# Finer interleaving of the first-norm modulation with the early ada chunks and the v projection

A Trainium2 kernel in raw Bass, reviewed for correctness before it was run.

## The reference

~~~python
import functools
import jax, jax.numpy as jnp
from jax import lax
import numpy as np
D_MODEL = 1024
BATCH = 1
SEQ = 128
DEPTH = 1
DEC_BATCH = 1
DEC_SEQ = 256
PAST_LEN = 128
GRID_W = 64
H_A = 8
DH_A = 64
D_A = H_A * DH_A
WIN_H_MAX = 8
WIN_W = 16
KEY_BLOCK_W = 2 * WIN_W
D_CONV = 512
CONV_W = 3
H_C = 4
DK_C = 128
DV_C = 128
D_CK = H_C * DK_C
D_CV = H_C * DV_C
CHUNK = 16
N_EXPERTS = 64
N_GROUPS = 8
EXPERTS_PER_GROUP = N_EXPERTS // N_GROUPS
TOPK_GROUPS = 4
TOP_K = 8
D_EXPERT = 256
D_SHARED = 256
ROUTED_SCALE = 2.5
N_MOD = 6
EPS = 1e-6
NEG_BIG = -1e30
LOG_FLOOR = 1e-30
SPLIT_SIZES = (D_A, D_A, D_A, D_CONV, D_CONV, D_CONV, D_CK, D_CK, D_CK, D_CV, D_CV, D_MODEL, D_MODEL, D_MODEL)
D_IN = 3 * D_A + 3 * D_CONV + 3 * D_CK + 2 * D_CV + 3 * D_MODEL
kernel_name = 'hybrid_diffusion_na_conv_hgrn2_moe_step'
def rmsnorm(x, g):
    xf = x.astype(jnp.float32)
    y = xf * lax.rsqrt(jnp.mean(xf * xf, axis=-1, keepdims=True) + EPS)
    return (y * g.astype(jnp.float32)).astype(x.dtype)
def lower_bounds(p):
    sm = jax.nn.softmax(p.astype(jnp.float32), axis=0)
    return jnp.cumsum(sm, axis=0) - sm[0:1]
def ctx_attention(q, k, v):
    bsz, t, h, dh = q.shape
    s = jnp.einsum('bqhd,bkhd->bhqk', q, k).astype(jnp.float32) * (dh ** -0.5)
    p = jax.nn.softmax(s, axis=-1).astype(v.dtype)
    return jnp.einsum('bhqk,bkhd->bqhd', p, v).reshape(bsz, t, h * dh)
def na_latent(q, k, v, ck, cv, rpb_l):
    bsz, t, h, dh = q.shape
    rows = t // GRID_W
    kh = min(WIN_H_MAX, rows)
    nbw = GRID_W // WIN_W
    r = np.arange(rows)
    row_idx = np.clip(r - kh // 2, 0, rows - kh)[:, None] + np.arange(kh)[None, :]
    cols = np.arange(GRID_W)
    col_start = np.clip(cols - WIN_W // 2, 0, GRID_W - WIN_W)
    blk_start = np.minimum(col_start[::WIN_W], GRID_W - KEY_BLOCK_W)
    col_idx = blk_start[:, None] + np.arange(KEY_BLOCK_W)[None, :]
    q_cols = cols.reshape(nbw, WIN_W)
    q_start = col_start.reshape(nbw, WIN_W)
    kc = col_idx[:, None, :]
    valid = (kc >= q_start[:, :, None]) & (kc < q_start[:, :, None] + WIN_W)
    dc_idx = np.clip(kc - q_cols[:, :, None] + WIN_W - 1, 0, 2 * WIN_W - 2)
    dr_idx = row_idx - r[:, None] + WIN_H_MAX - 1
    bias = rpb_l[:, dr_idx[:, None, None, :, None], dc_idx[None, :, :, None, :]]
    bias = jnp.where(valid[None, None, :, :, None, :], bias.astype(jnp.float32), NEG_BIG)
    bias = bias.transpose(1, 2, 0, 3, 4, 5).reshape(rows, nbw, h, WIN_W, kh * KEY_BLOCK_W)
    ri = row_idx[:, None, :, None]
    ci = col_idx[None, :, None, :]
    kg = k.reshape(bsz, rows, GRID_W, h, dh)
    vg = v.reshape(bsz, rows, GRID_W, h, dh)
    n_lat = kh * KEY_BLOCK_W
    k_blk = kg[:, ri, ci].reshape(bsz, rows, nbw, n_lat, h, dh)
    v_blk = vg[:, ri, ci].reshape(bsz, rows, nbw, n_lat, h, dh)
    qb = q.reshape(bsz, rows, nbw, WIN_W, h, dh)
    scale = dh ** -0.5
    s_lat = jnp.einsum('brjqhd,brjnhd->brjhqn', qb, k_blk).astype(jnp.float32) * scale + bias
    s_ctx = jnp.einsum('brjqhd,bchd->brjhqc', qb, ck).astype(jnp.float32) * scale
    p = jax.nn.softmax(jnp.concatenate([s_lat, s_ctx], axis=-1), axis=-1).astype(v.dtype)
    o = (jnp.einsum('brjhqn,brjnhd->brjqhd', p[..., :n_lat], v_blk)
         + jnp.einsum('brjhqc,bchd->brjqhd', p[..., n_lat:], cv))
    return o.reshape(bsz, t, h * dh)
def conv_branch(u, gb, gc, w):
    z = gc * u
    zp = jnp.pad(z, ((0, 0), (1, 1), (0, 0)))
    y = w[0] * zp[:, :-2] + w[1] * zp[:, 1:-1] + w[2] * zp[:, 2:]
    return gb * y
def gla_chunk(q, k, v, logf, s0):
    bsz, t, h, dk = q.shape
    dv = v.shape[-1]
    n = t // CHUNK
    def blk(a):
        return a.reshape(bsz, n, CHUNK, h, a.shape[-1]).transpose(0, 3, 1, 2, 4)
    q, k, v, logf = blk(q), blk(k), blk(v), blk(logf)
    b = jnp.cumsum(logf, axis=3)
    causal = np.tril(np.ones((CHUNK, CHUNK), dtype=bool))
    diff = b[:, :, :, :, None, :] - b[:, :, :, None, :, :]
    decay = jnp.exp(jnp.where(causal[:, :, None], diff, NEG_BIG))
    attn = jnp.einsum('bhntd,bhnsd,bhntsd->bhnts', q, k, decay)
    o_intra = jnp.einsum('bhnts,bhnsv->bhntv', attn, v)
    b_last = b[:, :, :, -1:, :]
    kv = jnp.einsum('bhnsd,bhnsv->bhndv', k * jnp.exp(b_last - b), v)
    chunk_decay = jnp.exp(b_last[:, :, :, 0, :])
    def step(s, inp):
        dec, kv_n = inp
        return dec[..., None] * s + kv_n, s
    s_final, s_prev = lax.scan(step, s0, (jnp.moveaxis(chunk_decay, 2, 0), jnp.moveaxis(kv, 2, 0)))
    o_inter = jnp.einsum('bhntd,nbhdv->bhntv', q * jnp.exp(b), s_prev)
    o = (o_intra + o_inter).transpose(0, 2, 3, 1, 4).reshape(bsz, t, h, dv)
    return o, s_final
def hgrn_branch(q, zf, zb, i, og, lb_f, lb_b, norm_g, s0f, s0b):
    bsz, t, _ = q.shape
    f32 = jnp.float32
    qh = q.astype(f32).reshape(bsz, t, H_C, DK_C)
    vh = i.astype(f32).reshape(bsz, t, H_C, DV_C)
    def gates(z, lb):
        z = z.astype(f32).reshape(bsz, t, H_C, DK_C)
        lb = lb.reshape(H_C, DK_C)
        logf = jnp.logaddexp(jnp.log1p(-lb) + jax.nn.log_sigmoid(z), jnp.log(jnp.maximum(lb, LOG_FLOOR)))
        key = (1.0 - lb) * jax.nn.sigmoid(-z)
        return logf, key
    lf_f, k_f = gates(zf, lb_f)
    lf_b, k_b = gates(zb, lb_b)
    o_f, s_f = gla_chunk(qh, k_f, vh, lf_f, s0f)
    rev = lambda a: jnp.flip(a, axis=1)
    o_b, s_b = gla_chunk(rev(qh), rev(k_b), rev(vh), rev(lf_b), s0b)
    o = o_f + rev(o_b)
    o = o * lax.rsqrt(jnp.mean(o * o, axis=-1, keepdims=True) + EPS) * norm_g.astype(f32).reshape(H_C, DV_C)
    o = o.reshape(bsz, t, D_CV) * jax.nn.silu(og.astype(f32))
    return o.astype(q.dtype), s_f, s_b
def moe(x, lp):
    n_tok = x.shape[0]
    s = jax.nn.sigmoid((x @ lp['w_router']).astype(jnp.float32))
    sel = s + lp['b_router'].astype(jnp.float32)
    grp_score = lax.top_k(sel.reshape(n_tok, N_GROUPS, EXPERTS_PER_GROUP), 2)[0].sum(-1)
    _, gidx = lax.top_k(grp_score, TOPK_GROUPS)
    gmask = jax.nn.one_hot(gidx, N_GROUPS, dtype=jnp.float32).sum(-2) > 0
    emask = jnp.repeat(gmask, EXPERTS_PER_GROUP, axis=-1)
    _, eidx = lax.top_k(jnp.where(emask, sel, NEG_BIG), TOP_K)
    w = jnp.take_along_axis(s, eidx, axis=-1)
    w = w / jnp.sum(w, axis=-1, keepdims=True) * ROUTED_SCALE
    combine = jnp.einsum('nk,nke->ne', w, jax.nn.one_hot(eidx, N_EXPERTS, dtype=jnp.float32)).astype(x.dtype)
    hg = jnp.einsum('nd,edf->nef', x, lp['w_gate'])
    hu = jnp.einsum('nd,edf->nef', x, lp['w_up'])
    hid = jax.nn.silu(hg) * hu * combine[:, :, None]
    y = jnp.einsum('nef,efd->nd', hid, lp['w_down'])
    sh = (jax.nn.silu(x @ lp['w_sh_gate']) * (x @ lp['w_sh_up'])) @ lp['w_sh_down']
    return y + sh
def trunk_layer(h, ada, lp, attend, s0f, s0b):
    bsz, t, _ = h.shape
    sh1, sc1, g1, sh2, sc2, g2 = jnp.split(ada, N_MOD, axis=-1)
    n = rmsnorm(h, lp['norm1_g']) * (1 + sc1) + sh1
    split_idx = np.cumsum(SPLIT_SIZES)[:-1].tolist()
    (qa, ka, va, u, gb, gc, qc, zf, zb, ic, oc, ga, gbr, gcr) = jnp.split(n @ lp['w_in'], split_idx, axis=-1)
    heads = lambda a: a.reshape(bsz, t, H_A, DH_A)
    ka, va = heads(ka), heads(va)
    o_a = attend(heads(qa), ka, va)
    o_b = conv_branch(u, gb, gc, lp['w_conv'])
    o_c, s_f, s_b = hgrn_branch(qc, zf, zb, ic, oc, lp['lb_f'], lp['lb_b'], lp['hgrn_g'], s0f, s0b)
    mix = (jax.nn.sigmoid(ga) * (o_a @ lp['w_br_a'])
           + jax.nn.sigmoid(gbr) * (o_b @ lp['w_br_b'])
           + jax.nn.sigmoid(gcr) * (o_c @ lp['w_br_c'])) @ lp['w_out']
    h = h + g1 * mix
    n2 = rmsnorm(h, lp['norm2_g']) * (1 + sc2) + sh2
    y = moe(n2.reshape(bsz * t, D_MODEL), lp).reshape(bsz, t, D_MODEL)
    h = h + g2 * y
    return h, ka, va, s_f, s_b
def setup_inputs(seed: int = 0) -> dict:
    key = jax.random.key(seed)
    ks = jax.random.split(key, 32)
    f32 = jnp.float32
    nrm = lambda kk, shape, sc: jax.random.normal(kk, shape, f32) * sc
    D = D_MODEL
    return {
        'x_prompt': nrm(ks[0], (BATCH, SEQ, D), 1.0),
        'x_sample': nrm(ks[1], (DEC_BATCH, DEC_SEQ, D), 1.0),
        'cache_k': nrm(ks[2], (DEC_BATCH, DEPTH, PAST_LEN, H_A, DH_A), 1.0),
        'cache_v': nrm(ks[3], (DEC_BATCH, DEPTH, PAST_LEN, H_A, DH_A), 1.0),
        'state_hgrn': nrm(ks[4], (DEC_BATCH, DEPTH, 2, H_C, DK_C, DV_C), 0.5),
        'c': nrm(ks[5], (DEC_BATCH, D), 1.0),
        'c_ctx': nrm(ks[6], (D,), 1.0),
        'norm1_g': 1.0 + nrm(ks[7], (DEPTH, D), 0.01),
        'norm2_g': 1.0 + nrm(ks[8], (DEPTH, D), 0.01),
        'w_ada': nrm(ks[9], (DEPTH, D, N_MOD * D), 0.3 * D ** -0.5),
        'b_ada': nrm(ks[10], (DEPTH, N_MOD * D), 0.01),
        'w_in': nrm(ks[11], (DEPTH, D, D_IN), D ** -0.5),
        'rpb': nrm(ks[12], (DEPTH, H_A, 2 * WIN_H_MAX - 1, 2 * WIN_W - 1), 0.1),
        'w_conv': nrm(ks[13], (DEPTH, CONV_W, D_CONV), CONV_W ** -0.5),
        'lb_fwd': nrm(ks[14], (DEPTH, D_CK), 0.1),
        'lb_bwd': nrm(ks[15], (DEPTH, D_CK), 0.1),
        'hgrn_norm_g': 1.0 + nrm(ks[16], (DEPTH, D_CV), 0.01),
        'w_br_a': nrm(ks[17], (DEPTH, D_A, D), D_A ** -0.5),
        'w_br_b': nrm(ks[18], (DEPTH, D_CONV, D), D_CONV ** -0.5),
        'w_br_c': nrm(ks[19], (DEPTH, D_CV, D), D_CV ** -0.5),
        'w_out': nrm(ks[20], (DEPTH, D, D), D ** -0.5),
        'w_router': nrm(ks[21], (DEPTH, D, N_EXPERTS), D ** -0.5),
        'b_router': nrm(ks[22], (DEPTH, N_EXPERTS), 0.01),
        'w_gate': nrm(ks[23], (DEPTH, N_EXPERTS, D, D_EXPERT), D ** -0.5),
        'w_up': nrm(ks[24], (DEPTH, N_EXPERTS, D, D_EXPERT), D ** -0.5),
        'w_down': nrm(ks[25], (DEPTH, N_EXPERTS, D_EXPERT, D), D_EXPERT ** -0.5),
        'w_sh_gate': nrm(ks[26], (DEPTH, D, D_SHARED), D ** -0.5),
        'w_sh_up': nrm(ks[27], (DEPTH, D, D_SHARED), D ** -0.5),
        'w_sh_down': nrm(ks[28], (DEPTH, D_SHARED, D), D_SHARED ** -0.5),
        'final_norm_g': 1.0 + nrm(ks[29], (D,), 0.01),
    }
def reference(x_prompt, x_sample, cache_k, cache_v, state_hgrn, c, c_ctx, norm1_g, norm2_g, w_ada, b_ada,
              w_in, rpb, w_conv, lb_fwd, lb_bwd, hgrn_norm_g, w_br_a, w_br_b, w_br_c, w_out, w_router,
              b_router, w_gate, w_up, w_down, w_sh_gate, w_sh_up, w_sh_down, final_norm_g):
    f32 = jnp.float32
    lbs_f = lower_bounds(lb_fwd)
    lbs_b = lower_bounds(lb_bwd)
    def layer_params(l):
        return {'norm1_g': norm1_g[l], 'norm2_g': norm2_g[l], 'w_in': w_in[l], 'w_conv': w_conv[l],
                'lb_f': lbs_f[l], 'lb_b': lbs_b[l], 'hgrn_g': hgrn_norm_g[l],
                'w_br_a': w_br_a[l], 'w_br_b': w_br_b[l], 'w_br_c': w_br_c[l], 'w_out': w_out[l],
                'w_router': w_router[l], 'b_router': b_router[l], 'w_gate': w_gate[l], 'w_up': w_up[l],
                'w_down': w_down[l], 'w_sh_gate': w_sh_gate[l], 'w_sh_up': w_sh_up[l], 'w_sh_down': w_sh_down[l]}
    h = x_prompt
    zero_state = jnp.zeros((x_prompt.shape[0], H_C, DK_C, DV_C), f32)
    ks_list, vs_list, st_list = [], [], []
    for l in range(DEPTH):
        ada = jax.nn.silu(c_ctx) @ w_ada[l] + b_ada[l]
        h, k_l, v_l, s_f, s_b = trunk_layer(h, ada, layer_params(l), ctx_attention, zero_state, zero_state)
        ks_list.append(k_l)
        vs_list.append(v_l)
        st_list.append(jnp.stack([s_f, s_b], axis=1))
    y_prompt = rmsnorm(h, final_norm_g)
    new_cache_k = jnp.stack(ks_list, axis=1)
    new_cache_v = jnp.stack(vs_list, axis=1)
    new_state_hgrn = jnp.stack(st_list, axis=1)
    g = x_sample
    for l in range(DEPTH):
        ada = (jax.nn.silu(c) @ w_ada[l] + b_ada[l])[:, None, :]
        attend = functools.partial(na_latent, ck=cache_k[:, l], cv=cache_v[:, l], rpb_l=rpb[l])
        g, _, _, _, _ = trunk_layer(g, ada, layer_params(l), attend,
                                    state_hgrn[:, l, 0].astype(f32), state_hgrn[:, l, 1].astype(f32))
    y_sample = rmsnorm(g, final_norm_g)
    return (y_prompt, y_sample, new_cache_k, new_cache_v, new_state_hgrn)
_drawn_inputs = setup_inputs
def setup_inputs(seed=0):
    import zlib
    import numpy as np
    out = dict(_drawn_inputs(seed))
    spreads = {}
    factors = {'cache_k': 3.963,
     'cache_v': 10.663,
     'state_hgrn': 30.156,
     'norm1_g': 5.281,
     'norm2_g': 14.317,
     'b_ada': 2.895,
     'rpb': 49.465,
     'hgrn_norm_g': 39.192,
     'final_norm_g': 34.444}
    for name, (base, spread) in spreads.items():
        noise = np.random.default_rng([zlib.crc32(name.encode()), seed]).standard_normal(out[name].shape)
        drawn = base * np.exp(spread * noise) if base else spread * noise
        out[name] = __import__('jax').numpy.asarray(drawn.astype(out[name].dtype))
    for name, factor in factors.items():
        out[name] = (out[name] * factor).astype(out[name].dtype)
    return out
~~~

## The kernel before

This version passed the check below.

Parts that the change does not touch are left out, as marked.

~~~python
from contextlib import ExitStack
import numpy as np
import concourse.bass as bass
from concourse import mybir
F32 = mybir.dt.float32
F32R = mybir.dt.float32r
I32 = mybir.dt.int32
U32 = mybir.dt.uint32
ALU = mybir.AluOpType
ACT = mybir.ActivationFunctionType
AX = mybir.AxisListType
P = 128
D = 1024
KD = D // P
NT = 3
T = NT * P
CTX = P
GRID_W = 64
NH, DH = 8, 64
HC = 4
WCH = 512
NE, TOPK, NG, TOPG = 64, 8, 8, 4
DE = 256
ROUTED_SCALE = 2.5
EPS = 1e-6
NEG_BIG = -1e30
LOG_FLOOR = 1e-30
LEVELS = (2, 4, 8, 16, 32, 64, 128)
LATE = ([("src", 1)] + [("br", i) for i in range(4)] + [("src", 2)] + [("br", i) for i in range(4, 8)])
LATE_LOW_AT = {4: [("src", 1), ("br", 0)], 5: [("br", 1)], 6: [("br", 2)], 7: [("br", 3)], 9: [("src", 2)],
               10: [("br", 4)], 12: [("br", 5)], 14: [("br", 6)], 16: [("br", 7)]}
CG = 32
HALF = P // 2
BIG0 = NE
RTAB = P
RPAD = RTAB + 8
UNITS_MAX = NE // 2 * 3
BODY = 12
PASSES = UNITS_MAX // BODY
BR_EARLY = 7
HO_BANK = (6, 4, 5)
SH_BANK = (4, 5, 0)
WS, XGS, AHEAD, GAHEAD = 4, 3, 4, 3
NOWHERE = 4096
TAIL_BANK = (0, 2, 6)
PT_BANK = (4, 6, 7)
K_ID, K_SEL, K_MASK, K_LEV, K_SCAN, K_TRI, K_ONE, K_R128, K_TOK, K_COL, K_T8, K_END, K_SUB = range(13)
K_W = [P, 2 * P, GRID_W, 7 * P, T, P, P, P, NT * 4, 2, NG * NG, 0, RTAB]
K_AT = [sum(K_W[:i]) for i in range(14)]
C_N1, C_N2, C_C, C_ADA, C_LB, C_CONV, C_HG = range(7)
C_W = [KD, KD, 2 * KD, 4 * KD, 2 * HC, 12, HC]
C_AT = [sum(C_W[:i]) for i in range(8)]
def shape_constants():
# ... lines 54 to 63 left out
    put(K_SCAN, np.tile((np.arange(T) % P != 0).astype(np.float32), (P, 1)))
# ... lines 65 to 68 left out
    put(K_R128, np.tile(p[None, :].astype(np.float32), (P, 1)))
# ... lines 70 to 74 left out
    put(K_SUB, np.tile(np.where(r < BIG0, r % 2 * HALF - 1, -1 - P * (r - BIG0))[None].astype(np.float32), (P, 1)))
    g = np.arange(NG)
    put(K_T8, np.tile((g[None, :] < g[:, None]).astype(np.float32).reshape(1, -1), (P, 1)))
    return k
IN_CHUNKS = ["v", "ic", "q", "k", "u", "gb", "gc", "qc", "zf", "zb", "oc"] + [f"g{n}" for n in range(6)]
TOK_CHUNKS = ("v", "ic")
ADA_IN = {name: 4 + n for n, name in enumerate(("qc", "zf", "zb", "oc", "g0", "g1", "g2", "g3"))}
ADA_PLACE = {c: n for n, c in enumerate((4, 5, 10, 11, 6, 7, 8, 9))}
EARLY = 4
STREAM = ([x for n, name in enumerate(IN_CHUNKS)
# ... lines 85 to 88 left out
SLOT_OF = {key: n for n, key in enumerate(STREAM)}
ISSUE = list(range(len(STREAM)))
# ... lines 91 to 93 left out
NSLOT = 3
SPLIT = ("q", "k", "u", "gb", "gc", "qc", "zf", "zb", "oc")
def projection_units():
    units = []
    for n in range(EARLY):
        units.append(("ada", n, 0))
    for c, name in enumerate(IN_CHUNKS):
        for j in range(NT if name in TOK_CHUNKS else 4):
            units.append((name, c, j))
            if j == 2 and name in ADA_IN:
                units.append(("ada", ADA_IN[name], 0))
    return units
UNITS = projection_units()
AFTER = {}
for _n, (_name, _c, _j) in enumerate(UNITS):
    AFTER[("ada", _c) if _name == "ada" else _name] = _n + 1
FOUR_BANKS = AFTER["zf"]
SPLIT_G = [n for n, (name, c, j) in enumerate(UNITS) if name[0] == "g" and name[1].isdigit()]
def unit_stages(n):
    name, c, j = UNITS[n]
    s = [("unit", n)]
    if n + 1 == AFTER["v"]:
        s.append(("n_low",))
    if n + 3 == AFTER["oc"]:
        s.append(("n_move",))
    if n + 2 == AFTER["oc"]:
        s += [("split_g", SPLIT_G[0]), ("split_g", SPLIT_G[1])]
    if n in SPLIT_G[:-2]:
        s.append(("split_g", SPLIT_G[SPLIT_G.index(n) + 2]))
    nxt = IN_CHUNKS[c + 1] if name != "ada" and c + 1 < len(IN_CHUNKS) else None
    if nxt in SPLIT:
        if name in TOK_CHUNKS and j < 2:
            s.append(("split", nxt, j))
        elif name not in TOK_CHUNKS and j % 2:
            s.append(("split", nxt, j // 2))
    return s
def schedule():
    s = [("csilu",), ("norm1",), ("unit", 0), ("xt", 0), ("modt", 0), ("unit", 1), ("xt", 1), ("modt", 1), ("mods", 0)]
    for k in range(KD):
        s.append(("vk", k))
        if k in (1, 2):
            s.append(("unit", k + 1))
        if k == 3:
            s += [("modt", 2), ("modt", 3), ("mods", 1), ("ic_split",), ("n_high",)]
    att = s_heads = 0
    fill = []
    for n, (name, c, j) in enumerate(UNITS):
        if n < EARLY:
            continue
        if n + 1 > AFTER["zb"]:
            if name == "ada":
                fill[-1] += unit_stages(n)
            else:
                fill.append(unit_stages(n))
            continue
        s += unit_stages(n)
        if n + 1 > AFTER["k"] and att <= NH and j % 2 == 0 and name != "ada":
            if att > 0:
                s.append(("probs_t", att - 1))
            if att < NH:
                s.append(("scores", att))
            att += 1
        elif att > 0 and j % 2 == 1 and name != "ada" and s_heads < att - 1:
            s.append(("values", s_heads))
            s_heads += 1
        if name == "zf":
            s.append(("conv", j))
        if n + 1 == AFTER["k"]:
            s.append(("cache",))
    stages = [(("gates",), 3), (("decays",), 1), (("sums",), 3), (("ops", 0), 1)]
    for i in range(16):
# ... lines 165 to 184 left out
SCHEDULE = schedule()
assert SLOT_OF["sh", 0] % NSLOT == 0
assert [x for x in SCHEDULE if x[0] == "values"][-1][1] == NH - 1
def trunk(nc, x, consts, cols, b_gate, w_ada, w_in, w_br, w_out, rpb, cache_k, cache_v, state, w_router, b_router,
          w_sh_gate, w_sh_up, w_sh_down, w_gate, w_up, w_down, final_g, y, new_k, new_v, new_state):
    ada_rows = nc.dram_tensor("ada_rows", (P // CG, 2, 8 * WCH), F32, kind="Internal").ap()
    gate_rows = nc.dram_tensor("gate_rows", (4 * D,), F32, kind="Internal").ap()
    n2_rows = nc.dram_tensor("n2_rows", (T, D), F32, kind="Internal").ap()
    y_parts = nc.dram_tensor("y_parts", (T * TOPK, D), F32, kind="Internal").ap()
    with ExitStack() as ctx:
        def sb(name, shape, dt=F32):
            return ctx.enter_context(nc.sbuf_tensor(name, shape, dt))
        def sem(name):
            return ctx.enter_context(nc.semaphore(name))
        PS = ctx.enter_context(nc.psum_tensor("PS", [P, 8, 512], F32))
        K = sb("K", [P, K_AT[K_END]])
        C = sb("C", [P, C_AT[7]])
# ... lines 202 to 207 left out
        def with_rounded(name, shape, n):
            with nc.sbuf_tensor(name + "_r", [P, n], F32R) as r:
# ... lines 210 to 219 left out
        ring = bigA[:, :].rearrange("p (s n) -> p s n", s=NSLOT)
        def cut(t, at, shape, names="abcd"):
            n = int(np.prod(shape))
            v = t[:, at:at + n]
# ... lines 224 to 227 left out
        G = cut(bigB, 0, (24, T))
        X = cut(bigB, 0, (NT, D))
        XN = cut(bigB, 3072, (NT, D))
        ADA = bigB[:, 6144:8192]
        EARLY_W = [bigB[:, 9216:13312], bigB[:, 13312:17408], bigB[:, 17408:21504], bigD[:, 0:4096]]
        pair = sel[:, :, 0]
        NHI = cut(bigB_r, 0, (KD, T))
        NLO = cut(nT_r, 0, (KD, T))
        WHI = cut(bigB_r, 3072, (2, KD, 256))
        WLO = cut(bigA_r, 0, (NSLOT, KD, 512))
        NHI2 = cut(bigC_r, 0, (KD, T))
        GHI = [cut(bigC_r, 3072, (KD, P)), cut(bigB_r, 12288, (KD, P))]
        ICH = cut(bigB_r, 13824, (KD, WCH))
        CK = bigB[:, 8192:8704]
        CKO = bigB[:, 8704:9216]
        ATT = 9216
        Q = cut(bigB, ATT, (4, T))
        KT = cut(bigB, ATT + 1536, (4, T))
        V = cut(bigB, ATT + 3072, (NT, 512))
        E = cut(bigB, ATT, (2, 768))
        QX = bigB[:, ATT + 1536:ATT + 2304]
        KX = bigB[:, ATT + 2304:ATT + 3072]
        KH = cut(bigB, ATT, (4, HC, P))
        KHT = cut(bigB, ATT + 2048, (4, HC, P))
        ST2 = cut(bigB, ATT, (2, HC, P))
        XH = cut(bigB, ATT, (NT, D))
        T1 = OQ = bigB[:, ATT + 3072:ATT + 3584]
        FG = bigB[:, ATT + 3584:ATT + 4608]
        UU = cut(bigB, 13824, (4, T))
        AT_ = cut(bigB, 13824, (HC, NT, P))
        OCT = UU
        GB = cut(bigB, 15360, (4, T))
        GC = cut(bigB, 16896, (4, 388))
        ZP = cut(bigB, 18448, (4, 388))
        KEY = cut(bigB, 16896, (2, HC, T))
        QC = cut(bigB, 20000, (HC, T))
        Z = cut(bigB, 21536, (2, HC, T))
        ADA_T = [bigB[:, 7168:7680], bigB[:, 7680:8192]]
        BIAS = cut(bigC, 0, (2, 2, T))
        CV = bigC[:, 1536:2048]
        CKT = cut(bigC, 2048, (4, P))
        SB = cut(bigC, 2560, (3, T))
        PR = cut(bigC, 3712, (3, T))
        PT = cut(bigC, 4864, (3, 2 * P))
        PTC = bigC[:, 5632:5760]
        EB = Z[:, :, :, CTX:T]
        STC = cut(bigC, 2048, (2, HC, P))
        OS = [bigC[:, 3072 + 512 * m:3584 + 512 * m] for m in range(NT)]
        MODP = cut(bigC, 5632, (2, 4, 2 * KD))
        ST = cut(bigC, 4608, (2, HC, P))
        GBC = cut(bigC, 0, (2, 2, D))
        csil_flat = csil[:, :, :].rearrange("p k c -> p (k c)")
        GRC = cut(csil_flat, 0, (8, 16))
        BGC = csil_flat[:, 128:144]
        SRC_H = [None, cut(nT_r, 0, (4, T)), cut(nT_r, 4 * T, (4, T))]
        SRC_L = [None, cut(bigB_r, 15360, (4, T)), cut(bigB_r, 13824, (4, T))]
        BRH = [cut(bigB_r, 16896 + 1024 * i, (4, 2 * P)) for i in range(7)] + [cut(bigB_r, 15360, (4, 2 * P))]
        IC = cut(bigD, 0, (NT, 512))
        OG = cut(bigD, 1536, (HC, T))
        OA = cut(bigD, 3072, (4, T))
        WSLOT = [bigB[:, 0:6144], bigA[:, 6144:12288], bigA[:, 0:6144], bigB[:, 13824:19968]]
        GU_W = [w[:, 0:4096].rearrange("p (g k n) -> p g k n", g=2, k=KD) for w in WSLOT]
        DN_W = [w[:, 4096:6144].rearrange("p (k n) -> p k n", k=2) for w in WSLOT]
# ... lines 291 to 293 left out
        XG = [bigB[:, 19968:20992], bigB[:, 20992:22016], nT_flat[:, 0:D]]
        HID = cut(bigB, 8192, (2, DE))
        HT = cut(bigB, 8704, (2, 2, P))
        HTH = cut(bigB_r, 8704, (2, 2, P))
        HTL = cut(bigB_r, 12288, (2, 2, P))
        DNH = cut(bigC_r, 0, (2, D))
        DNL = [cut(bigB_r, 4096, (2, D)), cut(bigA_r, 10240, (2, D))]
        SHO = [bigC[:, 0:D], bigC[:, D:2 * D], nT_flat[:, 2 * D:3 * D]]
        XT = cut(bigB, 6144, (2, KD, P))
        YS = cut(bigB, 22016, (2, D))
        HS = cut(bigB, 24064, (2, DE))
        WR = cut(bigD, 0, (KD, NE))
        BR = bigD[:, 512:576]
        SG = cut(bigD, 576, (NT, NE))
        SE = cut(bigD, 768, (NT, NE))
        SM = cut(bigD, 960, (NT, NE))
        MK = cut(bigD, 1152, (NT, NE))
        WW = cut(bigD, 1344, (NT, NE))
        M8 = cut(bigD, 1536, (NT, NG, 8))
        GB8 = cut(bigD, 1728, (NT, 8))
        CNT, BIG, END, STA, EON, TMP = (bigD[:, 2112 + 64 * i:2176 + 64 * i] for i in range(6))
        NSM, NBG, STS, STB, RC = (bigD[:, 1536 + 64 * i:1600 + 64 * i] for i in range(5))
        RK = cut(bigD, 1856, (NT, NE))
        TE = cut(bigC, 4864, (7, P))
        TER = cut(bigD, 3808, (NT, P))
        TAB = cut(bigD_r, 2496, (NT, RPAD, 3))
        POSR = cut(bigC, 4864, (NT, RPAD))
        GS = cut(bigD, 4160, (NT, NG))
        GK = cut(bigD, 4184, (NT, NG))
        T8 = cut(bigD, 4208, (NT, 8))
        WSUM = bigD[:, 4232:4235]
        SUBC = bigD[:, 4280:4280 + RTAB]
        RHS = cut(bigD_r, 4408, (2, 2, NT, 4))
        OH = cut(bigC_r, 4096, (2, NT, P))
        WC = bigD[:, 4260:4260 + BODY]
        NCNT = bigD[:, 4272:4273]
        IDX = sb("IDX", [P, BODY, 2], I32)
        ROW = sb("ROW", [1, RTAB + 4], I32)
        YG = ([cut(bigA, i, (2, D)) for i in (0, 2048, 6144, 8192)]
              + [cut(bigB, i, (2, D)) for i in (0, 2048, 6144, 13824, 15872, 19968)]
              + [cut(nT_flat, D, (2, D)), cut(bigD, 0, (2, D))])
        OHT = cut(bigC, 0, (2, NT, P))
        ACC = bigC[:, D:2 * D]
        TOKF = small[:, 92:94]
        SHG = cut(bigA, 0, (KD, 2 * DE))
        SHD = cut(bigA, 4096, (2, D))
        YN = XH
# ... lines 341 to 503 left out
        def half_of(name, half):
            c = IN_CHUNKS.index(name)
            w = slot(("in", c)).rearrange("p (k n) -> p k n", k=KD)
            cols = slice(half * 256, (half + 1) * 256)
            return w[:, :, cols], WLO[:, SLOT_OF["in", c] % NSLOT, :, cols], 2 * SPLIT.index(name) + half
        def gate_unit(n):
            _, c, j = UNITS[n]
            w = slot(("in", c)).rearrange("p (k n) -> p k n", k=KD)
            cols = slice(j * P, (j + 1) * P)
            return w[:, :, cols], WLO[:, SLOT_OF["in", c] % NSLOT, :, cols], SPLIT_G.index(n)
        def unit_count(eng):
# ... lines 515 to 517 left out
        def _(sp):
            sp.dma_start(C[:], cols).then_inc(in_cols, 16)
            wi = w_in.rearrange("(p k) n -> p k n", k=KD)
            wa = w_ada.rearrange("(p k) n -> p k n", k=KD)
            order = {n: i for i, n in enumerate(["q", "k", "v", "u", "gb", "gc", "qc", "zf", "zb", "ic", "oc"])}
            sp.dma_start(K[:, 0:K_AT[K_LEV]], consts[:, 0:K_AT[K_LEV]]).then_inc(in_x, 16)
            for n in ISSUE:
                src, i = STREAM[n]
                if n < 2:
                    for c in (2 * n, 2 * n + 1):
                        sp.dma_start(EARLY_W[c].rearrange("p (k n) -> p k n", k=KD),
                                     wa[:, :, c * WCH:(c + 1) * WCH]).then_inc(early_ada[c], 16)
                if n == NSLOT:
                    sp.dma_start(K[:, K_AT[K_LEV]:K_AT[K_END]], consts[:, K_AT[K_LEV]:K_AT[K_END]]).then_inc(in_small, 16)
                    sp.dma_start(CK, cache_k).then_inc(in_cache, 16)
                    sp.dma_start(CV, cache_v).then_inc(in_cache, 16)
                before = STREAM[n - NSLOT] if n >= NSLOT else ("", 0)
                if n >= NSLOT:
                    free_after(sp, before)
                dst = ring[:, n % NSLOT, :]
                if src == "ada":
                    a = wa[:, :, i * WCH:(i + 1) * WCH]
                    sp.dma_start(dst.rearrange("p (k n) -> p k n", k=KD), a).then_inc(loaded[n % NSLOT], 16)
                elif src == "in":
                    i = order.get(IN_CHUNKS[i], i)
                    a = wi[:, :, i * WCH:(i + 1) * WCH]
                    sp.dma_start(dst.rearrange("p (k n) -> p k n", k=KD), a).then_inc(loaded[n % NSLOT], 16)
                elif src == "br":
                    a = w_br[i].rearrange("(k p) n -> p k n", p=P)
                    sp.dma_start(dst.rearrange("p (k n) -> p k n", k=4), a).then_inc(loaded[n % NSLOT], 16)
                elif src == "out":
                    if i == 0:
# ... lines 550 to 553 left out
                        sp.dma_start(SUBC, consts[:, K_AT[K_SUB]:K_AT[K_SUB] + RTAB]).then_inc(fin_loaded, 16)
                    a = w_out.rearrange("(k p) n -> p k n", p=P)[:, :, i * WCH:(i + 1) * WCH]
                    sp.dma_start(dst.rearrange("p (k n) -> p k n", k=KD), a).then_inc(loaded[n % NSLOT], 16)
                elif src == "sh":
# ... lines 558 to 569 left out
                if before[0] == "ada" and before[1] >= 4:
# ... lines 571 to 573 left out
                    for g in range(P // CG):
                        sp.dma_start(ada_rows[g, :, at:at + WCH], ADA_T[c % 2][CG * g:CG * g + 2, :]).then_inc(ada_out[c % 2], 16)
            wg = w_gate.rearrange("e (p k) n -> e p (k n)", k=KD)
            wu = w_up.rearrange("e (p k) n -> e p (k n)", k=KD)
# ... lines 578 to 628 left out
        def _(act):
# ... lines 630 to 635 left out
            for ev in SCHEDULE:
                st = ev[0]
                if st == "csilu":
                    act.wait_ge(in_cols, 16)
                    act.wait_ge(zeroed, 1)
                    nc.scalar.activation(csil[:, :, 0:2].rearrange("p k v -> p v k"),
                                         cc(C_C).rearrange("p (v k) -> p v k", v=2), ACT.Silu).then_inc(csil_ready, 1)
                elif st == "norm1":
                    act.wait_ge(in_x, 32)
# ... lines 645 to 809 left out
                elif st == "late_act":
                    b = ev[1]
                    if b == 0:
                        act.wait_ge(ho_ready, NT)
                        act.wait_ge(ada_out[0], 256)
                        act.wait_ge(ada_out[1], 256)
                        act.dma_start(GRC, ada_rows[:, :, 0:4 * WCH].rearrange("g v (p c) -> p (g v) c", c=16)).then_inc(ada_back, 16)
                        for i in range(2):
                            cols = ada_rows[:, :, (4 + 2 * i) * WCH:(6 + 2 * i) * WCH].rearrange("g v (p k) -> p (g v) k", k=KD)
                            act.dma_start(MODP[:, i, :, :].rearrange("p g (v k) -> p (g v) k", v=2), cols).then_inc(ada_back, 16)
                        act.dma_start(XH, x.rearrange("(m p) d -> p m d", p=P)).then_inc(in_xh, 16)
                        act.dma_start(BGC, b_gate[0].rearrange("(p c) -> p c", c=16)).then_inc(bg_loaded, 16)
# ... lines 822 to 854 left out
                    act.wait_ge(wo_taken, 2 * m + 2)
                    nc.scalar.activation(XN2[:, m, :], XH[:, m, :], ACT.Square,
                                         accum_out=small[:, m:m + 1]).then_inc(ssq2, 1)
                    act.wait_ge(ms2, m + 1)
                    nc.scalar.activation(small[:, 8 + m:9 + m], small[:, 4 + m:5 + m], ACT.Sqrt).then_inc(root2, 1)
                    if m == NT - 1:
                        nc.scalar.activation(small[:, 84:85], small[:, 83:84], ACT.Sigmoid)
                elif st == "norm_t" and ev[1] == NT - 1:
                    m = ev[1]
                    act.wait_ge(mod_ready, 3)
                    act.wait_ge(n2_ready, m)
                    act.wait_ge(xnt2, 2 * m + 2)
                    for k in range(4, KD):
                        nc.scalar.activation(nT[:, k, m * P:(m + 1) * P], PS[:, 1, k % 4 * P:(k % 4 + 1) * P], ACT.Identity,
                                             bias=modc[:, 2, 1, k:k + 1], scale=modc[:, 3, 1, k:k + 1]).then_inc(xt_copied, 1)
                elif st == "rows":
                    m = ev[1]
                    for hf in range(2):
                        act.wait_ge(n2t_ready, 2 * m + hf + 1)
# ... lines 874 to 1007 left out
        def _(dve):
# ... lines 1009 to 1019 left out
            def one_hots(turn2, s, b):
                halves = [(0, P, BIG0 + s)] if s < 2 else [(0, HALF, 0), (HALF, P, 1)]
                for h, (lo, hi, at) in enumerate(halves):
                    place = POSR[:, :, bass.ds(turn2 + at, 1)].broadcast_to([P, NT, hi - lo])
                    slots = kc(K_R128)[:, lo:hi].unsqueeze(1).broadcast_to([P, NT, hi - lo])
                    nc.vector.tensor_tensor(OH[:, b, :, lo:hi], slots, place, ALU.is_equal)
                    ins = nc.vector.tensor_copy(RHS[:, b, h, :, 1:4],
                                                TAB[:, :, bass.ds(turn2 + at, 1), :].rearrange("p m o c -> p m (o c)").bitcast(F32))
                ins.then_inc(oh_done, 1)
            def take_index(u, p, s):
                dve.wait_ge(ix_ready, u + 1)
                for h, (lo, hi) in enumerate([(0, P)] if s < 2 else [(0, HALF), (HALF, P)]):
                    ix = PS[lo:hi, 4, 4 * h:4 * h + 4]
                    nc.vector.tensor_reduce(WC[lo:hi, p:p + 1], ix[:, 2:4], AX.X, ALU.add)
                    ins = nc.vector.tensor_scalar(IDX[lo:hi, p, :], ix[:, 0:2], float(NOWHERE), None, ALU.add)
                ins.then_inc(idx_done, 1)
            def modulate(k0):
                for k in range(k0, k0 + 4):
                    dve.wait_ge(xt_copied, k + 1)
                    for v, toks in enumerate((slice(0, CTX), slice(CTX, T))):
                        ins = nc.vector.tensor_scalar(nT[:, k, toks], nT[:, k, toks], modc[:, 1, v, k:k + 1],
                                                      modc[:, 0, v, k:k + 1], ALU.mult, ALU.add)
                        if v == 0:
                            ins.then_inc(dve_order, 1)
                            chain[0] += 1
                        else:
                            ins.then_inc(n_ready, 1)
                if k0 > 0:
                    dve.wait_ge(n_ready, KD)
                    dve.wait_ge(dve_order, chain[0])
            def mod_columns(which, ks, norm, cnt, src):
                n = ks.stop - ks.start
                b = cc(C_ADA).rearrange("p (s k) -> p s k", s=4)
                for s in range(2):
                    link(nc.vector.tensor_tensor(modc[:, which + s, :, ks], src[:, s, :, ks],
                                                 b[:, which + s, ks].unsqueeze(1).broadcast_to([P, 2, n]), ALU.add))
                link(nc.vector.tensor_scalar(modc[:, which + 1, :, ks], modc[:, which + 1, :, ks], 1.0, None, ALU.add))
                nc.vector.tensor_tensor(modc[:, which + 1, :, ks], modc[:, which + 1, :, ks],
                                        norm[:, ks].unsqueeze(1).broadcast_to([P, 2, n]), ALU.mult).then_inc(mod_ready, 1)
                dve.wait_ge(mod_ready, cnt)
            def take_level(i):
                dve.wait_ge(lev_ready, i + 1)
# ... lines 1062 to 1086 left out
            for ev in SCHEDULE:
                st = ev[0]
                if st == "norm1":
                    dve.wait_ge(ssq_done, NT)
                    nc.vector.tensor_scalar(small[:, 4:4 + NT], small[:, 0:NT], 1.0 / D, EPS, ALU.mult, ALU.add).then_inc(ssq_of, 1)
# ... lines 1092 to 1094 left out
                    for m in range(NT):
                        nc.vector.tensor_scalar(XN[:, m, :], X[:, m, :], small[:, 12 + m:13 + m], None, ALU.mult).then_inc(xn_ready, 1)
                elif st == "ic_split":
                    dve.wait_ge(nhi_done, 1)
                    nc.vector.tensor_tensor(WLO[:, SLOT_OF["in", 1] % NSLOT, :, :],
# ... lines 1100 to 1106 left out
                elif st == "split_g":
                    lows.append(ev[1])
                    if SPLIT_G.index(ev[1]) == 2 or SPLIT_G.index(ev[1]) > 20:
                        low_part()
                elif st == "split":
                    w, low, i = half_of(*ev[1:])
                    dve.wait_ge(whi_done, i + 1)
                    nc.vector.tensor_tensor(low, w, WHI[:, i % 2, :, :].bitcast(F32), ALU.subtract).then_inc(wlo_done, 1)
                elif st == "mods":
                    hf = ev[1]
                    dve.wait_ge(in_cols, 16)
                    dve.wait_ge(modt_ready, hf + 1)
                    mod_columns(0, slice(4 * hf, 4 * hf + 4), cc(C_N1), hf + 1,
                                PS[:, 7, 0:32].rearrange("p (s k v) -> p s v k", s=2, v=2))
                    modulate(4 * hf)
                elif st == "scores":
                    h = ev[1]
                    for u in range(3):
                        i = 3 * h + u
                        dve.wait_ge(s_ready, i + 1)
                        if h > 0:
                            dve.wait_ge(exp_ready, 3 * h)
                        if u < 2:
                            dve.wait_ge(bias_masked, 2 * h + 2)
# ... lines 1131 to 1136 left out
                        nc.vector.tensor_reduce(small[:, 16 + u:17 + u], SB[:, u, 0:w], AX.X, ALU.max,
                                                negate=True).then_inc(max_ready, 1)
                    for u in range(3):
                        i = 3 * h + u
# ... lines 1141 to 1195 left out
                elif st == "ops":
# ... lines 1197 to 1204 left out
                    if l < 7:
                        L = LEVELS[l]
# ... lines 1207 to 1286 left out
                elif st == "hout_t":
# ... lines 1288 to 1290 left out
                    for h in range(HC):
                        ins = nc.vector.scalar_tensor_tensor(OCT[:, h, m * P:(m + 1) * P], PS[:, 7, h * P:(h + 1) * P],
                                                             cc(C_HG)[:, h:h + 1], OG[:, h, m * P:(m + 1) * P], ALU.mult, ALU.mult)
                        if h < HC - 1:
                            link(ins)
# ... lines 1296 to 1314 left out
                            dve.wait_ge(br_taken, i + 1)
                            nc.vector.tensor_tensor(G[:, j, :], G[:, j, :], g, ALU.add).then_inc(mix_done, 1)
                            if br == 1 and j == KD - 1:
                                dve.wait_ge(mix_done, KD)
                        late_lows(i)
                elif st == "mod2":
                    dve.wait_ge(ada_back, 48)
                    link(nc.vector.tensor_tensor(MODP[:, :, 0:2, :], MODP[:, :, 0:2, :], MODP[:, :, 2:4, :], ALU.add))
                    link(nc.vector.tensor_tensor(MODP[:, :, 0, :], MODP[:, :, 0, :], MODP[:, :, 1, :], ALU.add))
                    mod_columns(2, slice(0, KD), cc(C_N2), 3, MODP[:, :, 0, :].rearrange("p s (v k) -> p s v k", v=2))
                elif st == "wout":
                    m = ev[1]
                    hf = ev[2]
                    s = slice(hf * 512, (hf + 1) * 512)
                    dve.wait_ge(in_xh, 16)
                    dve.wait_ge(gate_out, 48)
                    dve.wait_ge(wo_ready, 2 * m + hf + 1)
                    link(nc.vector.tensor_tensor(T1, PS[:, 6 + hf, :], GBC[:, 0, min(m, 1), s], ALU.mult))
                    nc.vector.tensor_tensor(XH[:, m, s], XH[:, m, s], T1, ALU.add).then_inc(wo_taken, 1)
# ... lines 1334 to 1488 left out
            def rows_of(m, chunks):
                for n, c in enumerate(chunks):
                    i = 4 * m + c
                    dve.wait_ge(y_back[i], 32 if i < EARLY else 16)
                    if n == 0:
                        link(nc.vector.tensor_tensor(ACC, YG[i][:, 0, :], YG[i][:, 1, :], ALU.add))
# ... lines 1495 to 1528 left out
        def _(pe):
# ... lines 1530 to 1542 left out
            for ev in SCHEDULE:
# ... lines 1544 to 1546 left out
                elif st == "unit":
# ... lines 1548 to 1553 left out
                    elif n >= 2:
                        pe.wait_ge(unit_taken, EARLY if n in (AFTER["v"], AFTER["v"] + 1) else n - 1)
                    if n == FOUR_BANKS:
                        pe.wait_ge(s_taken, 3 * NH)
# ... lines 1558 to 1570 left out
                    else:
# ... lines 1572 to 1600 left out
                        elif tok:
                            cols, low, out = slice(j * P, (j + 1) * P), WLO[:, SLOT_OF["in", c] % NSLOT, :, :], PS[:, bank, :]
                            pe.wait_ge(nhi_done, 2)
                            pe.wait_ge(nlo_done, 1)
# ... lines 1605 to 1607 left out
                            for k in range(KD):
                                if j == 0:
                                    pe.wait_ge(nlo_done, k + 2)
                                last = mm(out, NLO[:, k, cols], ICH[:, k, :], start=False, stop=(k == KD - 1))
                            last.then_inc(unit_ready, 1)
                        else:
                            product(PS[:, bank, 0:T], lambda k: w[:, k, j * P:(j + 1) * P], lambda k: nT[:, k, :], KD).then_inc(unit_ready, 1)
                elif st == "modt":
                    c = ev[1]
                    hf, s_ = c // 2, c % 2
                    pe.wait_ge(unit_taken, c + 1)
                    pe.wait_ge(in_x, 32)
                    for k in range(4 * hf, 4 * hf + 4):
                        at = c * WCH + k % 4 * P
                        last = mm(PS[:, 7, (s_ * KD + k) * 2:(s_ * KD + k) * 2 + 2], ADA[:, at:at + P], pair, start=True, stop=True)
                    if s_ == 1:
                        last.then_inc(modt_ready, 1)
                elif st == "vk":
                    k = ev[1]
                    if k == 0:
                        arrived(pe, ("in", 0))
                        pe.wait_ge(xt_copied, KD)
                    pe.wait_ge(n_ready, k + 1)
                    w = slot(("in", 0)).rearrange("p (k n) -> p k n", k=KD)
                    for j in range(NT):
                        ins = mm(PS[:, bank_of(EARLY + j), :], nT[:, k, j * P:(j + 1) * P], w[:, k, :], start=(k == 0), stop=(k == KD - 1))
                        if k == KD - 1:
                            ins.then_inc(unit_ready, 1)
                elif st == "xt":
                    if ev[1] == 0:
                        pe.wait_ge(xn_ready, NT)
# ... lines 1639 to 1653 left out
                elif st == "scores":
# ... lines 1655 to 1658 left out
                    for u in range(3):
# ... lines 1660 to 1663 left out
                        if u < 2:
                            q = Q[o:o + DH, j, CTX + u * P:CTX + (u + 1) * P]
                            mm(PS[:, bank, 0:2 * P], q, KT[o:o + DH, j, CTX:T], start=True, stop=True)
                            mm(PS[:, bank, 2 * P:3 * P], q, CKT[o:o + DH, j, :], start=True, stop=True).then_inc(s_ready, 1)
                        else:
                            mm(PS[:, bank, 0:P], Q[o:o + DH, j, 0:CTX], KT[o:o + DH, j, 0:CTX], start=True, stop=True).then_inc(s_ready, 1)
                elif st == "probs_t":
                    h = ev[1]
# ... lines 1672 to 1680 left out
                elif st == "values":
# ... lines 1682 to 1687 left out
                    product(PS[o:o + DH, 5, 0:2 * P], lambda k: vs[k], lambda k: PT[:, k, :], 3)
                    mm(PS[o:o + DH, 5, 2 * P:3 * P], V[:, 0, h * DH:(h + 1) * DH], PTC, start=True, stop=True).then_inc(pv_ready, 1)
                elif st == "level":
                    i = ev[1]
# ... lines 1692 to 1821 left out
                elif st == "row":
                    pe.wait_ge(tab_ready, 1)
                    mm(PS[0:1, 1, 0:RTAB], NCNT, ident, start=True, stop=True)
                    mm(PS[0:1, 1, RTAB:2 * RTAB], RC[:, 0:1], ident, start=True, stop=True).then_inc(pr_ready, 1)
                elif st == "table_t":
                    pe.wait_ge(n2_rowed, 2 * NT)
# ... lines 1828 to 1942 left out
            with pe.Fori(0, PASSES) as pas:
                with pe.If(pas * BODY + 1 <= units):
                    for p in range(BODY):
                        i = pas * BODY + (1 + p)
                        with pe.If(i <= units):
                            step(i, p)
            def loaded_rows(m, c, first, stop):
                i = 4 * m + c
                pe.wait_ge(y_back[i], 32 if i < EARLY else 16)
                for r in range(2):
                    for hf in range(2):
                        last = mm(PS[:, TAIL_BANK[m] + hf, :], ident, YG[i][:, r, hf * 512:(hf + 1) * 512],
                                  start=(first and r == 0), stop=(stop and r == 1))
                return last
            def kept_rows(m, first, stop):
                for b in range(2):
                    for hf in range(2):
                        last = mm(PS[:, TAIL_BANK[m] + hf, :], OHT[:, b, m, :], YS[:, b, hf * 512:(hf + 1) * 512],
                                  start=(first and b == 0), stop=(stop and b == 1))
                return last
            loaded_rows(0, 0, True, False)
            pe.wait_ge(oht_done, 1)
            kept_rows(0, False, True).then_inc(part_ready, 1)
            kept_rows(1, True, False)
            loaded_rows(1, 0, False, False)
            loaded_rows(1, 1, False, True).then_inc(part_ready, 1)
            kept_rows(2, True, False)
            loaded_rows(2, 0, False, False)
            loaded_rows(2, 1, False, True).then_inc(part_ready, 1)
_OUTS = [("y", (T, D)), ("new_k", (P, 512)), ("new_v", (P, 512)), ("new_state", (2, HC, P, P))]
def kernel(**inputs):
    import concourse.bacc as _bacc
    from concourse.bass_utils import run_bass_kernel_spmd as _run
    a = {k: np.ascontiguousarray(v) for k, v in inputs.items()}
    pk = lambda v: v.reshape(P, KD)
    hp = lambda v: v.reshape(-1, P).T
    b_ada = a["b_ada"][0].reshape(6, D)
    cols = np.concatenate(
        [pk(a["norm1_g"][0]), pk(a["norm2_g"][0]), pk(a["c_ctx"]), pk(a["c"][0])]
        + [pk(b_ada[i]) for i in (0, 1, 3, 4)]
        + [hp(a["lb_fwd"][0]), hp(a["lb_bwd"][0]), hp(a["w_conv"][0]), hp(a["hgrn_norm_g"][0])], 1)
    w_ada = a["w_ada"][0]
    first = w_ada[:, 0:2 * D].reshape(D, 2, P, 2, 4).transpose(0, 3, 1, 4, 2).reshape(D, 2 * D)
    w_ada = np.concatenate([first, w_ada[:, 2 * D:]], 1)
    arrays = {
        "x": np.concatenate([a["x_prompt"][0], a["x_sample"][0]], 0),
        "consts": shape_constants(),
        "cols": cols,
        "b_gate": np.tile(np.concatenate([b_ada[2], b_ada[5]])[None], (2, 1)),
        "w_ada": w_ada,
        "w_in": a["w_in"][0],
        "w_br": np.concatenate([a["w_br_a"], a["w_br_b"], a["w_br_c"]], 0),
        "w_out": a["w_out"][0],
        "rpb": a["rpb"][0],
        "cache_k": a["cache_k"].reshape(P, 512),
        "cache_v": a["cache_v"].reshape(P, 512),
        "state": a["state_hgrn"][0, 0],
        "w_router": a["w_router"][0],
# ... lines 2001 to 2011 left out
    args = [nc.dram_tensor(f"in_{k}", v.shape, mybir.dt.from_np(v.dtype), kind="ExternalInput").ap() for k, v in arrays.items()]
    outs = [nc.dram_tensor(f"out_{k}", shape, F32, kind="ExternalOutput").ap() for k, shape in _OUTS]
    trunk(nc, *args, *outs)
    r = _run(nc, [{f"in_{k}": v for k, v in arrays.items()}], core_ids=[0]).results[0]
    y = r["out_y"]
    return (y[:P].reshape(1, P, D), y[P:].reshape(1, T - P, D),
            r["out_new_k"].reshape(1, 1, P, NH, DH), r["out_new_v"].reshape(1, 1, P, NH, DH),
            r["out_new_state"].reshape(1, 1, 2, HC, P, P))
~~~

## The change

The shift and scale columns of the first norm used to be made in two halves, each needing two of the four early ada chunks. The host now packs `w_ada` so that every early chunk carries both shift and scale for two of the eight k-slices. Each chunk can then be transposed, turned into modulation columns and applied on its own, and two v accumulation steps follow at once. The first chunk is also loaded ahead of the v weights and the other three after them, so the tensor engine starts on v sooner.

~~~diff
--- before.py
+++ after.py
@@ -127,15 +127,19 @@
         elif name not in TOK_CHUNKS and j % 2:
             s.append(("split", nxt, j // 2))
     return s
 def schedule():
-    s = [("csilu",), ("norm1",), ("unit", 0), ("xt", 0), ("modt", 0), ("unit", 1), ("xt", 1), ("modt", 1), ("mods", 0)]
-    for k in range(KD):
-        s.append(("vk", k))
-        if k in (1, 2):
-            s.append(("unit", k + 1))
-        if k == 3:
-            s += [("modt", 2), ("modt", 3), ("mods", 1), ("ic_split",), ("n_high",)]
+    s = [("csilu",), ("norm1",)]
+    for c in range(EARLY):
+        s.append(("unit", c))
+        if c == 0:
+            s.append(("xt", 0))
+        s += [("modt", c), ("mods", c)]
+        if c == 0:
+            s.append(("xt", 1))
+        if c == EARLY - 1:
+            s += [("ic_split",), ("n_high",)]
+        s += [("vk", 2 * c), ("vk", 2 * c + 1)]
     att = s_heads = 0
     fill = []
     for n, (name, c, j) in enumerate(UNITS):
         if n < EARLY:
@@ -523,9 +527,9 @@
             sp.dma_start(K[:, 0:K_AT[K_LEV]], consts[:, 0:K_AT[K_LEV]]).then_inc(in_x, 16)
             for n in ISSUE:
                 src, i = STREAM[n]
                 if n < 2:
-                    for c in (2 * n, 2 * n + 1):
+                    for c in (0,) if n == 0 else (1, 2, 3):
                         sp.dma_start(EARLY_W[c].rearrange("p (k n) -> p k n", k=KD),
                                      wa[:, :, c * WCH:(c + 1) * WCH]).then_inc(early_ada[c], 16)
                 if n == NSLOT:
                     sp.dma_start(K[:, K_AT[K_LEV]:K_AT[K_END]], consts[:, K_AT[K_LEV]:K_AT[K_END]]).then_inc(in_small, 16)
@@ -860,9 +864,9 @@
                     if m == NT - 1:
                         nc.scalar.activation(small[:, 84:85], small[:, 83:84], ACT.Sigmoid)
                 elif st == "norm_t" and ev[1] == NT - 1:
                     m = ev[1]
-                    act.wait_ge(mod_ready, 3)
+                    act.wait_ge(mod_ready, EARLY + 1)
                     act.wait_ge(n2_ready, m)
                     act.wait_ge(xnt2, 2 * m + 2)
                     for k in range(4, KD):
                         nc.scalar.activation(nT[:, k, m * P:(m + 1) * P], PS[:, 1, k % 4 * P:(k % 4 + 1) * P], ACT.Identity,
@@ -1033,9 +1037,9 @@
                     nc.vector.tensor_reduce(WC[lo:hi, p:p + 1], ix[:, 2:4], AX.X, ALU.add)
                     ins = nc.vector.tensor_scalar(IDX[lo:hi, p, :], ix[:, 0:2], float(NOWHERE), None, ALU.add)
                 ins.then_inc(idx_done, 1)
             def modulate(k0):
-                for k in range(k0, k0 + 4):
+                for k in range(k0, k0 + 2):
                     dve.wait_ge(xt_copied, k + 1)
                     for v, toks in enumerate((slice(0, CTX), slice(CTX, T))):
                         ins = nc.vector.tensor_scalar(nT[:, k, toks], nT[:, k, toks], modc[:, 1, v, k:k + 1],
                                                       modc[:, 0, v, k:k + 1], ALU.mult, ALU.add)
@@ -1043,9 +1047,9 @@
                             ins.then_inc(dve_order, 1)
                             chain[0] += 1
                         else:
                             ins.then_inc(n_ready, 1)
-                if k0 > 0:
+                if k0 + 2 == KD:
                     dve.wait_ge(n_ready, KD)
                     dve.wait_ge(dve_order, chain[0])
             def mod_columns(which, ks, norm, cnt, src):
                 n = ks.stop - ks.start
@@ -1112,14 +1116,14 @@
                     w, low, i = half_of(*ev[1:])
                     dve.wait_ge(whi_done, i + 1)
                     nc.vector.tensor_tensor(low, w, WHI[:, i % 2, :, :].bitcast(F32), ALU.subtract).then_inc(wlo_done, 1)
                 elif st == "mods":
-                    hf = ev[1]
+                    c = ev[1]
                     dve.wait_ge(in_cols, 16)
-                    dve.wait_ge(modt_ready, hf + 1)
-                    mod_columns(0, slice(4 * hf, 4 * hf + 4), cc(C_N1), hf + 1,
+                    dve.wait_ge(modt_ready, c + 1)
+                    mod_columns(0, slice(2 * c, 2 * c + 2), cc(C_N1), c + 1,
                                 PS[:, 7, 0:32].rearrange("p (s k v) -> p s v k", s=2, v=2))
-                    modulate(4 * hf)
+                    modulate(2 * c)
                 elif st == "scores":
                     h = ev[1]
                     for u in range(3):
                         i = 3 * h + u
@@ -1320,9 +1324,9 @@
                 elif st == "mod2":
                     dve.wait_ge(ada_back, 48)
                     link(nc.vector.tensor_tensor(MODP[:, :, 0:2, :], MODP[:, :, 0:2, :], MODP[:, :, 2:4, :], ALU.add))
                     link(nc.vector.tensor_tensor(MODP[:, :, 0, :], MODP[:, :, 0, :], MODP[:, :, 1, :], ALU.add))
-                    mod_columns(2, slice(0, KD), cc(C_N2), 3, MODP[:, :, 0, :].rearrange("p s (v k) -> p s v k", v=2))
+                    mod_columns(2, slice(0, KD), cc(C_N2), EARLY + 1, MODP[:, :, 0, :].rearrange("p s (v k) -> p s v k", v=2))
                 elif st == "wout":
                     m = ev[1]
                     hf = ev[2]
                     s = slice(hf * 512, (hf + 1) * 512)
@@ -1613,16 +1617,15 @@
                         else:
                             product(PS[:, bank, 0:T], lambda k: w[:, k, j * P:(j + 1) * P], lambda k: nT[:, k, :], KD).then_inc(unit_ready, 1)
                 elif st == "modt":
                     c = ev[1]
-                    hf, s_ = c // 2, c % 2
                     pe.wait_ge(unit_taken, c + 1)
                     pe.wait_ge(in_x, 32)
-                    for k in range(4 * hf, 4 * hf + 4):
-                        at = c * WCH + k % 4 * P
-                        last = mm(PS[:, 7, (s_ * KD + k) * 2:(s_ * KD + k) * 2 + 2], ADA[:, at:at + P], pair, start=True, stop=True)
-                    if s_ == 1:
-                        last.then_inc(modt_ready, 1)
+                    for s_ in range(2):
+                        for k in (2 * c, 2 * c + 1):
+                            at = c * WCH + (2 * s_ + k % 2) * P
+                            last = mm(PS[:, 7, (s_ * KD + k) * 2:(s_ * KD + k) * 2 + 2], ADA[:, at:at + P], pair, start=True, stop=True)
+                    last.then_inc(modt_ready, 1)
                 elif st == "vk":
                     k = ev[1]
                     if k == 0:
                         arrived(pe, ("in", 0))
@@ -1981,9 +1984,9 @@
         [pk(a["norm1_g"][0]), pk(a["norm2_g"][0]), pk(a["c_ctx"]), pk(a["c"][0])]
         + [pk(b_ada[i]) for i in (0, 1, 3, 4)]
         + [hp(a["lb_fwd"][0]), hp(a["lb_bwd"][0]), hp(a["w_conv"][0]), hp(a["hgrn_norm_g"][0])], 1)
     w_ada = a["w_ada"][0]
-    first = w_ada[:, 0:2 * D].reshape(D, 2, P, 2, 4).transpose(0, 3, 1, 4, 2).reshape(D, 2 * D)
+    first = w_ada[:, 0:2 * D].reshape(D, 2, P, EARLY, 2).transpose(0, 3, 1, 4, 2).reshape(D, 2 * D)
     w_ada = np.concatenate([first, w_ada[:, 2 * D:]], 1)
     arrays = {
         "x": np.concatenate([a["x_prompt"][0], a["x_sample"][0]], 0),
         "consts": shape_constants(),
~~~

## The check

The check is the build for the chip, then a run in the instruction-level simulator with its race detector on. The run must end, and the outputs must be finite and agree with the reference within bounds. The ways it can end:

A. it passes
B. a data race: two accesses to the same memory (SBUF, PSUM or DRAM) that nothing orders, a PSUM bank conflict among them
C. a semaphore race: a wait that different increments can meet, or an increment or clear that is not ordered with a wait and can change what the wait sees
D. deadlock or hang: instructions wait on each other for ever, whether the build finds the cycle, the simulator stops, or the run times out
E. NaN or inf turns up in an output or on the way
F. wrong values: finite, but they differ from the reference by more than the check allows
G. a read of memory that was never written or still holds another tile's data, or an access out of bounds
H. the build refuses the kernel: no space, an operand or instruction that the hardware rules do not allow, or a check of the builder such as low-precision accumulation
I. the chip stops the program with an error

## The review, before the run

**Packing.** The new `reshape(D, 2, P, EARLY, 2).transpose(0, 3, 1, 4, 2)` sends source column s·1024 + p·8 + 2c + r to c·512 + s·256 + r·128 + p. `modt` reads `c * WCH + (2 * s_ + k % 2) * P` for k = 2c, 2c+1, which is the same place. The destination `(s_ * KD + k) * 2` is unchanged, so the view `"p (s k v) -> p s v k"` still fits. `mod_columns` slices only k = 2c and 2c+1, both written by `modt` c.

**PSUM bank 7.**
- PE writes it in `modt` c and DVE reads it in `mods` c.
- Write before read: `modt_ready` rises once per chunk, on the last of four matmuls, and DVE waits for c+1.
- Read before the next write: `modt` c+1 follows `vk` 2c+1 on PE. That step waits `n_ready` >= 2c+2, which `modulate(2c)` reaches only after `mod_columns` has drained through `mod_ready`.
- Each `start=True` clears written-bits across the bank but leaves the data, as before.

**Banks of the v accumulation.** This place deserves the least trust, because `bank_of` is not shown.
- Unit 1 now runs between `vk` steps; formerly only units 2 and 3 did.
- The waits show the mapping. Unit n waits `unit_taken` >= n-1, so units 1 and 3 share a bank. Units 7 and 8 wait only for `EARLY`, so the alternating pair is disjoint from the three v banks.
- Unit 3 already ran inside the v accumulation, so unit 1's bank is safe there too.
- Unit 1 has no `unit_taken` wait, but `vk` 0 ahead of it waits `xt_copied` >= KD, so any transpose bank is drained.

**xt moved.** `xt` 1 now comes after `mods` 0 in the schedule. `modulate(0)` needs only `xt_copied` >= 2. PE reaches `xt` 1 without waiting on DVE's modulation, so no cycle forms. `xt` 1 already followed `modt` 0 on PE and had to leave bank 7 intact. ACT writes nT slices 4–7 while DVE modifies slices 0–1, which are disjoint.

**Counts.**
- `mod_ready`: four early increments, then the fifth in `mod2`. Both the DVE count and the ACT wait became `EARLY + 1`.
- `n_ready`: 2 per chunk, 8 in all. The closing wait moved to `k0 + 2 == KD`, the last call.
- `dve_order`: `chain` still rises with every v == 0 op, so later `link` waits match.
- `unit_ready`: units 0–3 give 1–4, and `vk` 7 gives 5–7, in that order as before.
- `modt` c waits `unit_taken` c+1; the v units are taken later.

**modc.** Chunk c writes only its own two k columns. Earlier modulation reads are complete through `n_ready`, PE and `modt_ready`, and the columns differ anyway.

**Buffers reused.** `ICH` covers parts of `EARLY_W[1]` and `EARLY_W[2]`, `NHI` covers X, and `WHI` covers part of ADA. `ic_split` and `n_high` still follow units 0–3 and the last `mods` in the schedule. `n_ready` = 8 now implies `modt_ready` = 4, hence all ADA reads are done. The remaining doubt is an unseen wait in `ic_split` on an old value of `mod_ready` or `modt_ready`.

**DMA.** Each early chunk has its own `early_ada[c]` semaphore and its own destination. Only issue order changes: chunk 0, v weights, chunks 1–3, ic weights. That matches PE's order of need, and none of these DMAs waits on a later stage.

**Deadlock.** Every visible new wait points at an earlier event: `vk` 2c at `mods` c, `modt` c at `unit` c, `mods` c at `xt` 0 or 1.

**Numerics.** v still accumulates k = 0..7 in order, and the modulation arithmetic is the same.

Chances: A 86, B 5, C 1, D 3, E 1, F 3, G 0.5, H 0.5, I 0.

Forecast: A

## The result

The version passed the check. It also gave the right result on a Trainium2 chip.

## An earlier try

An earlier version of this change failed with a data race:

~~~text
PsumBankConflict: PSUM bank conflict (core 0): PE WRITE(PS) and the earlier Activation READ(PS) both use PSUM bank 4, partitions 0-31, and nothing orders them: the earlier instruction is Activation instruction #14 and engine PE is only synchronized with Activation instructions through #11. Two engines may not access one 2048-byte PSUM bank within the same 32-partition quadrant at the same time, reads included and whether or not their bytes overlap (here partitions 0-127 on Activation and 0-127 on PE): the bank is one single-ported RAM per partition and the hardware does not arbitrate. On trn2 the NEFF runs to completion and NRT reports TRAINIUM_NC_ERROR_TYPE_PSUM_COLLISION (NRT_EXEC_COMPLETED_WITH_ERR, code 1004), a colliding read can return corrupted data and a colliding Activation or DVE write is mostly dropped; measured for every pairing of a PE write, an Activation read or write and a DVE read or write in one block, clean across quadrants and across banks. Order the two with a semaphore wait, or put them on different banks. (neuron-cc's scheduler fences such pairs, in a pass concourse does not run; Tile serializes the accesses to each PSUM bank.)
[cut]
~~~

From that version to this one:

~~~diff
--- before.py
+++ after.py
@@ -1623,18 +1623,19 @@
                     for s_ in range(2):
                         for k in (2 * c, 2 * c + 1):
                             at = c * WCH + (2 * s_ + k % 2) * P
                             last = mm(PS[:, 7, (s_ * KD + k) * 2:(s_ * KD + k) * 2 + 2], ADA[:, at:at + P], pair, start=True, stop=True)
                     last.then_inc(modt_ready, 1)
                 elif st == "vk":
                     k = ev[1]
                     if k == 0:
                         arrived(pe, ("in", 0))
+                        pe.wait_ge(xt_copied, KD)
                     pe.wait_ge(n_ready, k + 1)
                     w = slot(("in", 0)).rearrange("p (k n) -> p k n", k=KD)
                     for j in range(NT):
                         ins = mm(PS[:, bank_of(EARLY + j), :], nT[:, k, j * P:(j + 1) * P], w[:, k, :], start=(k == 0), stop=(k == KD - 1))
                         if k == KD - 1:
                             ins.then_inc(unit_ready, 1)
                 elif st == "xt":
                     if ev[1] == 0:
                         pe.wait_ge(xn_ready, NT)
~~~

## Which parts matter

Each of these was run through the same check:

- the change without its part at lines 527 to 864 (from `for c in (2 * n, 2 * n + 1):`) of the kernel before: passed the check
- the change without its part at lines 1047 to 1121 (from `if k0 > 0:`) of the kernel before: was refused by the build ("IndexError: slice (Some(8), Some(12), None) for dimension 3 is out of range [0, 8] for [128, 4, 2, 8] /   line 2017, in kernel: trunk(nc, *args, *outs) /   line 1011, in trunk: @block.vector")
- the change without its part at lines 1617 to 1985 (from `hf, s_ = c // 2, c % 2`) of the kernel before: deadlocked ("DeadlockException: Deadlock detected! / simulate(): machine quiescent with 47 timeline(s) still parked — deadlock: /   core 0 I-1254: parked on SemWait { wait: SyncWait { sync_type: semaphore, id: 120, ant_name: Some("unit_ready"), wait_mode: sem_ge_imm, wait_value: Some(2), wait_reg: None }, receive_overhead_ns: 8 }")

## Why

**Transpose banks against the v accumulation.** This is the riskiest place, and the earlier try decides it.
- On PE the order is now `xt` 0, `modt` 0, `xt` 1, `vk` 0. ACT copies the transposes out of PSUM, and `xt_copied` counts those copies.
- `pe.wait_ge(n_ready, k + 1)` at `vk` 0 proves little about them. DVE reaches that increment after `dve.wait_ge(xt_copied, k + 1)` with k = 0, which is one copy of eight.
- `pe.wait_ge(xt_copied, KD)` under `if k == 0:` covers all eight. The earlier try differs from this version by that line alone. It failed with a PE write and an Activation read on bank 4, with PE synchronized only through Activation instruction #11 and nothing ordering its write against the read, #14.
- The line also stands in the kernel before, so the slip is to drop a wait that `n_ready` seems to imply.

**One increment per chunk.** `modt` now ends every trip with `last.then_inc(modt_ready, 1)`, and `mods` c waits for `c + 1`.
- The run without the new `modt` and packing deadlocked. The old code increments only at `s_ == 1`, so `modt` 0 gives nothing.
- On PE, `modt` 0 comes first, then `vk` 0, and only later `unit` 1 and `modt` 1. On DVE, `mods` 0 waits for `modt_ready` 1.
- PE stops at `vk` 0 for `n_ready`, which `mods` 0 must supply. `mods` 0 waits for the increment that `modt` 1 holds, behind `vk` 0.
- The printed waiter, `unit_ready` 2, fits this: `unit` 1 stands behind `vk` 0 as well.

**Column ranges.** `slice(2 * c, 2 * c + 2)` reaches 8 at c = 3. With the old DVE part, trip 2 asks for 8 to 12, and the build refused exactly that slice.

**Packing.** The host places shift and scale of k = 2c, 2c+1 inside chunk c, and `at = c * WCH + (2 * s_ + k % 2) * P` reads them there. By the indices, a change to one side only would pair wrong columns with finite values. That is not run: the run that put both back deadlocked first.

**Bank 7.** `modt` c+1 follows `vk` 2c+1 on PE. That step waits for `n_ready` 2c+2, which comes after DVE's reads in `mod_columns`. The next `modt` write therefore cannot meet the read.

**Counts and load order.**
- Four early increments of `mod_ready` make `mod2` the fifth, hence `EARLY + 1`.
- The run with the old load order and the old ACT wait of 3 passed. So the new ACT value is not what this check needs. `act.wait_ge(n2_ready, m)` probably carries that order, but its producers are left out.
- The DVE count was not run alone.
- The same run shows that the new load order of the early chunks is not needed to pass this check.

**Not settled.** `bank_of` and the body of `xt` are left out. The message does not say which PE instruction wrote bank 4 or which copy read it. Nothing shown measures whether the new order is faster.

## On a chip

This version gave the right result on a Trainium2 chip, so nothing is open for that run. The PSUM page of the Trainium skill says the hardware does not arbitrate between engines on one bank and quadrant, and that a collision leads to status 1004 and possibly wrong data. The safety of other timings therefore rests on the semaphore waits in the code.

## The review in hindsight

The forecast was right. The deciding step was the one on the v accumulation: "`vk` 0 ahead of it waits `xt_copied` >= KD, so any transpose bank is drained." The review called these banks the place to trust least, and the earlier try failed when that wait was missing. The review used the wait only to cover unit 1. It did not say that the `vk` matmuls may need it too, because `n_ready` 1 stands for only one copy.

One argument was too weak. The review cleared `xt` 1 with "`xt` 1 already followed `modt` 0 on PE and had to leave bank 7 intact." That shows the data survives, but not that the bank is free of another engine. In the old order `modt_ready` first rose after `modt` 1, so DVE's read of bank 7 could not overlap `xt` 1. Now it rises before `xt` 1, and no wait shown keeps the two apart. If `xt` 1 wrote other columns of bank 7, the new order might not be safe. The pass leaves the conclusion standing, but the `xt` body that would prove it is left out above.

The remaining doubt, a stale wait in `ic_split`, came to nothing.

## What to carry to other kernels

When a coarse stage is cut into finer ones, recheck what each semaphore value now proves: a count met through another engine may cover one copy out of a PSUM bank where the next write needs all of them. Move the increment to every new trip, because one left at the old spacing can fall behind the very wait that needs it. Check PSUM by bank and quadrant as well as by columns, since by the PSUM page of the Trainium skill two engines on one bank and quadrant at the same time collide even on disjoint columns.
